# A change to a kernel

A Trainium2 kernel in Tile for eight cores. Each change is traced through the code before it is run; then its result is given, and at the end why.

## The inputs

From the reference program:

~~~python
D_MODEL = 1024
BATCH = 1
SEQ = 1024
DEPTH = 1
BRANCH_WIDTH = D_MODEL // 2
N_BRANCHES = 3
GM_CHUNK = 128
GM_GROUPS = 8
GM_GROUP_DIM = BRANCH_WIDTH // GM_GROUPS
DN_HEADS = 4
DN_HEAD_DIM = BRANCH_WIDTH // DN_HEADS
DN_CHUNK = 64
CONV_WIDTH = 4
SB_HEADS = 8
SB_HEAD_DIM = BRANCH_WIDTH // SB_HEADS
SB_BLOCK = 128
D_FF = 4 * D_MODEL
NORM_EPS = 1e-6
PROJ_SIZES = (BRANCH_WIDTH, BRANCH_WIDTH, BRANCH_WIDTH, BRANCH_WIDTH, BRANCH_WIDTH, BRANCH_WIDTH, DN_HEADS, DN_HEADS, BRANCH_WIDTH, BRANCH_WIDTH, BRANCH_WIDTH, N_BRANCHES * D_MODEL)
P_IN = 9 * BRANCH_WIDTH + 2 * DN_HEADS + N_BRANCHES * D_MODEL
kernel_name = "hybrid_gated_gmlp_deltanet_stickbreaking"
_drawn_inputs = setup_float32
def setup_float32(seed: int = 0) -> dict:
    key = jax.random.key(0)
    ks = jax.random.split(key, 16)
    f32 = jnp.float32
    nrm = lambda k, shp: jax.random.normal(k, shp, f32)
    x = nrm(ks[0], (BATCH, SEQ, D_MODEL))
    norm_g = 1.0 + 0.05 * nrm(ks[1], (DEPTH, 4, D_MODEL))
    w_in = nrm(ks[2], (DEPTH, D_MODEL, P_IN)) * D_MODEL ** -0.5
    b_in = 0.01 * nrm(ks[3], (DEPTH, P_IN))
    sgu_ln_g = 1.0 + 0.05 * nrm(ks[4], (DEPTH, BRANCH_WIDTH))
    sgu_ln_b = 0.01 * nrm(ks[5], (DEPTH, BRANCH_WIDTH))
    w_spatial = nrm(ks[6], (DEPTH, GM_GROUPS, GM_CHUNK, GM_CHUNK)) * GM_CHUNK ** -0.5
    b_spatial = 1.0 + 0.05 * nrm(ks[7], (DEPTH, GM_GROUPS, GM_CHUNK))
    conv_w = nrm(ks[8], (DEPTH, CONV_WIDTH, 3 * BRANCH_WIDTH)) * CONV_WIDTH ** -0.5
    a_log = jnp.log(jax.random.uniform(ks[9], (DEPTH, DN_HEADS), f32, 1.0, 16.0))
    dt = jnp.exp(jax.random.uniform(ks[10], (DEPTH, DN_HEADS), f32, float(np.log(1e-3)), float(np.log(1e-1))))
    dt_bias = dt + jnp.log(-jnp.expm1(-dt))
    dn_norm_g = 1.0 + 0.05 * nrm(ks[11], (DEPTH, DN_HEAD_DIM))
    w_branch = nrm(ks[12], (DEPTH, N_BRANCHES, BRANCH_WIDTH, D_MODEL)) * BRANCH_WIDTH ** -0.5
    w_out = nrm(ks[13], (DEPTH, D_MODEL, D_MODEL)) * D_MODEL ** -0.5
    w_ff1 = nrm(ks[14], (DEPTH, D_MODEL, D_FF)) * D_MODEL ** -0.5
    w_ff2 = nrm(ks[15], (DEPTH, D_FF, D_MODEL)) * D_FF ** -0.5
    return {"x": x, "norm_g": norm_g, "w_in": w_in, "b_in": b_in,
            "sgu_ln_g": sgu_ln_g, "sgu_ln_b": sgu_ln_b, "w_spatial": w_spatial, "b_spatial": b_spatial,
            "conv_w": conv_w, "a_log": a_log, "dt_bias": dt_bias, "dn_norm_g": dn_norm_g,
            "w_branch": w_branch, "w_out": w_out, "w_ff1": w_ff1, "w_ff2": w_ff2}
def setup_float32(seed=0):
    import zlib
    import numpy as np
    out = dict(_drawn_inputs(seed))
    spreads = {}
    factors = {'b_in': 4.605, 'sgu_ln_g': 4.056, 'sgu_ln_b': 8.0, 'b_spatial': 2.834, 'dn_norm_g': 2.815}
    for name, (base, spread) in spreads.items():
        noise = np.random.default_rng([zlib.crc32(name.encode()), seed]).standard_normal(out[name].shape)
        drawn = base * np.exp(spread * noise) if base else spread * noise
        out[name] = jnp.asarray(drawn.astype(out[name].dtype))
    for name, factor in factors.items():
        out[name] = (out[name] * factor).astype(out[name].dtype)
    return out
def setup_inputs():
    return {k: jnp.asarray(v).astype(jnp.bfloat16) for k, v in setup_float32(0).items()}
~~~

## The kernel

This version passes the check below.

~~~python
import numpy as np
import ml_dtypes
import concourse.bass as bass
import concourse.tile as tile
from concourse import mybir
BF = mybir.dt.bfloat16
F32 = mybir.dt.float32
AF = mybir.ActivationFunctionType
OP = mybir.AluOpType
AX = mybir.AxisListType
CORES = ("core_a", "core_b", "hbm")
GROUPS = [list(range(8))]
EPS = 1e-6
def input_shard_spec():
    return {
        "x": (None, CORES, None),
        "w_spatial": (None, CORES, None, None),
        "b_spatial": (None, CORES, None),
        "sgu_ln_g": (None, CORES),
        "sgu_ln_b": (None, CORES),
    }
def _consts():
    i = np.arange(128)
    ident = np.eye(128)
    up_incl = (i[:, None] <= i[None, :]) * 1.0
    up_strict = (i[:, None] < i[None, :]) * 1.0
    lo_strict = (i[:, None] > i[None, :]) * 1.0
    lo_incl = (i[:, None] >= i[None, :]) * 1.0
    ones = np.ones((128, 128))
    mats = [ident, up_incl, up_strict, lo_strict, lo_incl, ones]
    for b in range(7):
        jj, ii = i[:, None], i[None, :]
        m = ((jj >> (b + 1)) == (ii >> (b + 1))) & (((ii >> b) & 1) == 1) & (((jj >> b) & 1) == 0)
        mats.append(m * 1.0)
    cb = np.concatenate(mats, axis=1).astype(np.float32)
    eh = np.zeros((128, 128), np.float32)
    for r in range(8):
        for p in range(128):
            if r // 2 == p // 32:
                eh[r, p] = 1.0 / 128
    cf = np.concatenate([up_incl, ones, eh], axis=1).astype(np.float32)
    return cb, cf
def kernel(tc, ins, outs):
    nc = tc.nc
    x, norm_g, w_in, b_in = ins["x"], ins["norm_g"], ins["w_in"], ins["b_in"]
    out = outs[0]
    cb_np, cf_np = _consts()
    cb_d = nc.inline_tensor(cb_np.astype(ml_dtypes.bfloat16), name="cstb")
    cf_d = nc.inline_tensor(cf_np, name="cstf")
    pid = nc.sync.partition_id()
    head = pid // 2
    half = pid % 2
    pidv = nc.vector.partition_id()
    headv = pidv // 2
    import contextlib
    with contextlib.ExitStack() as es:
        cp = es.enter_context(tc.sbuf_pool(name="cp", bufs=1))
        wp = es.enter_context(tc.sbuf_pool(name="wring", bufs=5))
        tp = es.enter_context(tc.sbuf_pool(name="tmp", bufs=2))
        ps = es.enter_context(tc.psum_pool(name="ps", bufs=1))
        def T(shape, dt=BF, name=None, **k):
            return cp.tile(shape, dt, name=name, **k)
        def bank(i, dt=F32):
            return ps.tile([128, 512 if dt == F32 else 1024], dt, name=f"B{i}", tag=f"B{i}")
        phases = {}
        marks = []
        def late(i):
            tc.add_manual_dep(i.ins, marks[0].ins.name, mybir.DependencyInfo(mybir.DependencyClass.NoSync, mybir.DependencyReason.DATA), reason="not before its operands are loaded")
        def A(ph, o, i, f, **k):
            r = nc.scalar.activation(o, i, f, **k)
            phases.setdefault(ph, []).append(r)
            return r
        def qt(shape, dt, name, tag="qa", bufs=4):
            return tp.tile(shape, dt, name=name, tag=tag, bufs=bufs)
        wv = w_in[0].rearrange("(kt p) c -> p kt c", p=128)
        bi = b_in[0]
        ld = nc.sync.dma_start
        ls = nc.scalar.dma_start
        cb = T([128, cb_np.shape[1]], name="cb")
        cf = T([128, cf_np.shape[1]], F32, name="cf")
        g0c = T([128, 8], name="g0c")
        g2c = T([128, 8], name="g2c")
        xo = T([128, 1024], name="xo")
        wtm = T([128, 8, 136], name="wtm", tag="wtm")
        wg = [T([128, 8, 128], name=f"wg{g}", tag=f"wg{g}") for g in range(4)]
        wz = T([128, 8, 64], name="wz")
        wg.append(wz)
        def sec(dst, off, w, idx, mul):
            ld(out=dst, in_=wv[:, :, bass.ds(idx * mul + off, w)])
        nc.scalar.dma_start(out=cb[:, 0:128], in_=cb_d[:, 0:128])
        nc.scalar.dma_start(out=g0c[:], in_=norm_g[0, 0].rearrange("(kt p) -> p kt", p=128))
        ld(out=xo[:], in_=x[0])
        bcol = T([128, 5], name="bcol")
        pidp = nc.scalar.partition_id()
        headp = pidp // 2
        sec(wtm[:, :, 0:64], 512, 64, pid, 64)
        sec(wtm[:, :, 64:128], 4104, 64, pid, 64)
        ld(out=wtm[:, :, 128:136], in_=wv[:, :, 3072:3080])
        sec(wg[0][:], 1024, 128, head, 128)
        sec(wg[1][:], 1536, 128, head, 128)
        sec(wg[2][:, :, 0:64], 3080, 64, pid, 64)
        sec(wg[2][:, :, 64:128], 2048, 64, pid, 64)
        sec(wg[3][:, :, 0:64], 3592, 64, pid, 64)
        sec(wg[3][:, :, 64:128], 0, 64, pid, 64)
        sec(wz[:], 2560, 64, pid, 64)
        brow = T([1, 136], name="brow")
        ls(out=brow[:, 0:64], in_=bi[bass.ds(pidp * 64 + 512, 64)].unsqueeze(0))
        ls(out=brow[:, 64:128], in_=bi[bass.ds(pidp * 64 + 4104, 64)].unsqueeze(0))
        ls(out=brow[:, 128:136], in_=bi[3072:3080].unsqueeze(0))
        def cbm(k):
            return cb[:, k * 128:(k + 1) * 128]
        ident, up_incl, up_strict, lo_strict, lo_incl, ones = [cbm(k) for k in range(6)]
        lev = [cbm(6 + b) for b in range(7)]
        Uf, onesf, eh = cf[:, 0:128], cf[:, 128:256], cf[:, 256:384]
        ones1 = cb[0:1, 5 * 128:6 * 128]
        junk = T([128, 1024], name="junk")
        mhalf = T([128, 1], F32, name="mhalf")
        nc.vector.memset(mhalf[:], -0.5)
        def powm(o, i, cols):
            nc.gpsimd.tensor_tensor(o, i, mhalf[:].to_broadcast([128, cols]) if cols > 1 else mhalf[:], OP.pow)
        def rstd(o, i, scale):
            nc.vector.tensor_scalar(o, i, scale, EPS, OP.mult, OP.add)
            powm(o, o, 1)
        ssx = T([128, 1], F32, name="ssx")
        nc.scalar.activation(junk[:], xo[:], AF.Square, accum_out=ssx[:])
        rstd(ssx[:], ssx[:], 1.0 / 1024)
        xn = T([128, 1024], name="xn", tag="nwT")
        nc.vector.tensor_scalar(xn[:], xo[:], ssx[:], None, OP.mult)
        hTo = [T([128, 512], name=f"hTo{i}") for i in range(2)]
        hTT = [T([128, 8, 512], name=f"hT{i}", tag=f"hT{i}") for i in range(2)]
        allst = T([128, 8, 48], F32, name="allst")
        yr = [T([128, 512], name=f"yr{b}") for b in range(3)]
        ssr = T([8, 128], F32, name="ssr")
        cc_cm = tc.collective(replica_groups=GROUPS, shared_outs=[hTT[0][:], hTT[1][:], allst[:], yr[0][:], yr[1][:], yr[2][:], ssr[:]], sems=6)
        cc = cc_cm.__enter__()
        inc_h = [None] * 2
        for i in range(2):
            p = bank(i, BF)
            for k in range(4):
                kk = i * 4 + k
                nc.tensor.transpose(p[:, k * 128:(k + 1) * 128], xn[:, kk * 128:(kk + 1) * 128], ident)
            nc.vector.tensor_mul(hTo[i][:].rearrange("p (a b) -> p a b", a=4), p[:, 0:512].rearrange("p (a b) -> p a b", a=4),
                                 g0c[:, i * 4:i * 4 + 4].unsqueeze(2).to_broadcast([128, 4, 128]))
            inc_h[i] = cc.remote_dma_broadcast_einops(hTT[i][:], hTo[i][:], remote_sem=cc.sems[4 + i], repeat="R p f -> S p R f")
        dtb = T([128, 1], name="dtb")
        alg = T([128, 1], name="alg")
        ls(out=cf[:], in_=cf_d[:, :])
        ls(out=cb[:, 128:], in_=cb_d[:, 128:])
        ls(out=dtb[:], in_=ins["dt_bias"][0, bass.ds(headp, 1)].partition_broadcast(128))
        ls(out=alg[:], in_=ins["a_log"][0, bass.ds(headp, 1)].partition_broadcast(128))
        for (off, idx, mul, w, p0, c) in [(1024, headp, 128, 128, 0, 0), (1536, headp, 128, 128, 0, 1),
                                          (3080, pidp, 64, 64, 0, 2), (2048, pidp, 64, 64, 64, 2),
                                          (3592, pidp, 64, 64, 0, 3), (0, pidp, 64, 64, 64, 3),
                                          (2560, pidp, 64, 64, 0, 4)]:
            ls(out=bcol[p0:p0 + w, c:c + 1], in_=bi[bass.ds(idx * mul + off, w)].unsqueeze(1))
        cwq = T([128, 4], name="cwq")
        cwk = T([128, 4], name="cwk")
        cwv = T([128, 4], name="cwv")
        cw = ins["conv_w"][0].rearrange("j c -> c j")
        ls(out=cwq[:], in_=cw[bass.ds(headp * 128, 128), :])
        ls(out=cwk[:], in_=cw[bass.ds(headp * 128 + 512, 128), :])
        ls(out=cwv[64:128, :], in_=cw[bass.ds(pidp * 64 + 1024, 64), :])
        dng = T([64, 1], name="dng")
        ld(out=dng[:], in_=ins["dn_norm_g"][0, bass.ds(half * 64, 64)].unsqueeze(1))
        wsp = T([128, 128], name="wsp")
        ld(out=wsp[:], in_=ins["w_spatial"][0, 0])
        bsp = T([1, 128], name="bsp")
        ld(out=bsp[:], in_=ins["b_spatial"][0, 0].unsqueeze(0))
        lng = T([128, 1], name="lng")
        ld(out=lng[64:128, :], in_=ins["sgu_ln_g"][0].unsqueeze(1))
        lnb = T([128, 64], name="lnb")
        ld(out=lnb[:], in_=ins["sgu_ln_b"][0].partition_broadcast(128))
        ld(out=g2c[:], in_=norm_g[0, 2].rearrange("(kt p) -> p kt", p=128))
        bgate = T([6, 512], name="bgate")
        ld(out=bgate[:], in_=bi[4616:7688].rearrange("(a b) -> a b", a=6))
        for i in range(2):
            cc.wait_inc(cc.sems[4 + i], inc_h[i], acquire=[hTT[i][:]])
        wgate = []
        for c in range(6):
            w = wp.tile([128, 8, 512], BF, name="wr", tag="wr")
            if c == 0:
                nc.vector.tensor_copy(w[0:1, 0, 0:1], hTT[0][0:1, 0, 0:1])
            ld(out=w[:], in_=wv[:, :, 4616 + c * 512:4616 + (c + 1) * 512])
            wgate.append(w)
        dq = T([128, 4, 128], name="dq")
        dk = T([128, 4, 128], name="dk")
        dv = T([128, 4, 64], name="dv")
        for (d, c, p0, w) in ((dq, cwq, 0, 128), (dk, cwk, 0, 128), (dv, cwv, 64, 64)):
            for j in range(4):
                nc.gpsimd.tensor_scalar(d[p0:p0 + w, j, :], ident[p0:p0 + w, p0:p0 + w], c[p0:p0 + w, j:j + 1], 1.0, OP.mult, OP.mult)
        av = T([128, 8, 64], F32, name="av")
        cv = T([128, 8, 64], name="cv")
        bd = T([128, 8, 8], F32, name="bd")
        stat = T([128, 8, 6], F32, name="stat")
        for n in range(8):
            p = bank([2, 3, 6, 7][n % 4])
            for k in range(8):
                nc.tensor.matmul(p[:, 0:136], lhsT=hTT[k // 4][:, n, (k % 4) * 128:(k % 4) * 128 + 128], rhs=wtm[:, k, :], start=(k == 0), stop=False)
            nc.tensor.matmul(p[:, 0:136], lhsT=ones1, rhs=brow[:], start=False, stop=True)
            A(0, av[:, n, :], p[:, 0:64], AF.Gelu)
            mk = nc.vector.tensor_copy(bd[:, n, :], p[:, 128:136])
            nc.vector.tensor_copy(cv[:, n, :], p[:, 64:128])
            marks.append(mk)
        beta = T([128, 8], F32, name="beta")
        dec = T([128, 8], F32, name="dec")
        nc.vector.tensor_copy(dec[:].unsqueeze(2), bd[:, :, bass.ds(headv + 4, 1)])
        nc.vector.tensor_copy(beta[:].unsqueeze(2), bd[:, :, bass.ds(headv, 1)])
        A(0, beta[:], beta[:], AF.Tanh, scale=0.5)
        nc.vector.tensor_scalar(beta[:], beta[:], 0.5, 0.5, OP.mult, OP.add)
        sm = T([128, 8], F32, name="sm")
        g8 = T([128, 8], F32, name="g8")
        al = T([128, 1], F32, name="al")
        nc.vector.tensor_scalar(dec[:], dec[:], dtb[:], None, OP.add)
        nc.vector.scalar_tensor_tensor(sm[:], dec[:], -1.0, dec[:], OP.mult, OP.min)
        A(1, sm[:], sm[:], AF.Exp)
        A(1, al[:], alg[:], AF.Exp)
        A(2, sm[:], sm[:], AF.Ln, bias=1.0)
        nc.vector.tensor_scalar(al[:], al[:], -1.0, None, OP.mult)
        nc.vector.scalar_tensor_tensor(g8[:], dec[:], 0.0, sm[:], OP.max, OP.add)
        nc.vector.tensor_scalar(g8[:], g8[:], al[:], None, OP.mult)
        pg = bank(2)
        nc.tensor.matmul(pg[:, 0:8], lhsT=Uf, rhs=g8[:], start=True, stop=True, skip_group_check=True)
        nc.tensor.matmul(pg[:, 8:16], lhsT=onesf, rhs=g8[:], start=True, stop=True, skip_group_check=True)
        gc = T([128, 16], F32, name="gc")
        nc.vector.tensor_copy(gc[:], pg[:, 0:16])
        eg = T([128, 8], F32, name="eg")
        et = T([128, 8], F32, name="et")
        egl = T([128, 8], F32, name="egl")
        nc.vector.tensor_sub(et[:], gc[:, 8:16], gc[:, 0:8])
        A(3, eg[:], gc[:, 0:8], AF.Exp)
        A(3, egl[:], gc[:, 8:16], AF.Exp)
        A(3, et[:], et[:], AF.Exp)
        for n in range(8):
            nc.vector.bn_stats(stat[:, n, :], av[:, n, :])
        inc_st = cc.remote_dma_broadcast_einops(allst[:], stat[:].rearrange("p a b -> p (a b)"), remote_sem=cc.sems[0], repeat="R p f -> S p R f")
        pT = [T([128, 1027], name=f"pT{g}", tag=f"pT{g}") for g in range(2)]
        pT2 = T([128, 1027], name="pT2", tag="pT2")
        cqT = T([64, 1024], name="cqT", tag="cqT")
        ckT = T([64, 1024], name="ckT", tag="ckT")
        uT = T([128, 1024], name="uT", tag="uT")
        zT = T([64, 1024], name="zT", tag="zT")
        for t in (pT[0], pT[1], pT2):
            nc.vector.memset(t[:, 0:3], 0.0)
        gi = [0]
        zbs = []
        def mmgroup(g, th):
            M = 128 if g < 4 else 64
            sl = slice(th * 512, th * 512 + 512)
            sl3 = slice(th * 512 + 3, th * 512 + 515)
            p = bank(4 + gi[0] % 2)
            gi[0] += 1
            for k in range(8):
                nc.tensor.matmul(p[0:M, :].rearrange("p (a b) -> p a b", a=4), lhsT=wg[g][:, k, :], rhs=hTT[k // 4][:, th * 4:th * 4 + 4, (k % 4) * 128:(k % 4 + 1) * 128],
                                 start=(k == 0), stop=(k == 7))
            if g < 2:
                nc.scalar.activation(pT[g][:, sl3], p[:], AF.Identity, bias=bcol[:, g:g + 1])
            elif g == 2:
                nc.vector.tensor_scalar(pT2[64:128, sl3], p[64:128], bcol[64:128, 2:3], None, OP.add)
                nc.vector.tensor_scalar(cqT[:, sl], p[0:64], bcol[0:64, 2:3], 0.125, OP.add, OP.mult)
            elif g == 3:
                nc.vector.tensor_scalar(ckT[:, sl], p[0:64], bcol[0:64, 3:4], None, OP.add)
                nc.vector.tensor_scalar(uT[64:128, sl], p[64:128], bcol[64:128, 3:4], None, OP.add)
            else:
                zb = qt([64, 512], F32, "zb")
                nc.vector.tensor_scalar(zb[:], p[0:64], bcol[0:64, 4:5], None, OP.add)
                zbs.append(zb)
        for g in (0, 1, 2):
            mmgroup(g, 0)
        DT = T([128, 8, 128], name="DT", tag="DT")
        for hh in range(2):
            s = slice(hh * 4, hh * 4 + 4)
            gb = qt([128, 4, 128], F32, "gb")
            nc.gpsimd.tensor_copy(gb[:], g8[:, s].unsqueeze(2).to_broadcast([128, 4, 128]))
            p = bank(2 + hh)
            for j in range(4):
                nc.tensor.matmul(p[:, j * 128:(j + 1) * 128], lhsT=gb[:, j, :], rhs=Uf, start=True, stop=True, skip_group_check=True)
            dif = qt([128, 4, 128], F32, "dif")
            for j in range(4):
                n = hh * 4 + j
                nc.vector.tensor_scalar(dif[:, j, :], p[:, j * 128:(j + 1) * 128], gc[:, n:n + 1], 0.0, OP.subtract, OP.min)
            A(3, DT[:, s, :], dif[:], AF.Exp)
            nc.gpsimd.tensor_mul(DT[:, s, :], DT[:, s, :], up_incl.unsqueeze(1).to_broadcast([128, 4, 128]))
        chT = T([128, 8, 4, 128], name="chT", tag="chT")
        kbt = T([128, 8, 128], name="kbt", tag="kbt")
        ktt = T([128, 8, 128], name="ktt")
        vbt = T([128, 8, 64], name="vbt")
        AT = T([128, 8, 128], name="AT", tag="AT")
        QKT = T([128, 8, 128], name="QKT")
        ssk = T([128, 8, 2], F32, name="ssk")
        scv = T([128, 6, 8], F32, name="scv")
        Ms = {}
        def conv(th):
            b0 = 2 * th
            s = slice(th * 4, th * 4 + 4)
            cs = tp.tile([128, 4, 320], BF, name="cs", tag="cs", bufs=2)
            for j4 in range(4):
                n = th * 4 + j4
                p = bank(b0 + j4 % 2)
                for (c0, c1, src, dd, p0) in ((0, 128, pT[0], dq, 0), (128, 256, pT[1], dk, 0), (256, 320, pT2, dv, 64)):
                    for j in range(4):
                        nc.tensor.matmul(p[:, c0:c1], lhsT=src[p0:128, n * 128 + j:n * 128 + j + 128], rhs=dd[p0:128, j, :], start=(j == 0), stop=(j == 3), skip_group_check=True)
                t = qt([128, 320], F32, "cth", "cth", 2)
                A(3, t[:], p[:, 0:320], AF.Tanh, scale=0.5)
                nc.vector.scalar_tensor_tensor(cs[:, j4, :], t[:], 1.0, p[:, 0:320], OP.add, OP.mult)
                sq = qt([128, 128], BF, "sq", "sq", 2)
                for a in range(2):
                    nc.vector.scalar_tensor_tensor(sq[:], cs[:, j4, a * 128:(a + 1) * 128], 0.25, cs[:, j4, a * 128:(a + 1) * 128], OP.mult, OP.mult, accum_out=ssk[:, n, a:a + 1])
            r = ssk[:, s, :]
            nc.vector.tensor_scalar(r, r, EPS, None, OP.add)
            powm(r.rearrange("p a b -> p (a b)"), r.rearrange("p a b -> p (a b)"), 8)
            v = [scv[:, i, s] for i in range(6)]
            nc.vector.tensor_scalar(v[0], ssk[:, s, 1], 0.5, None, OP.mult)
            nc.vector.tensor_scalar(v[2], ssk[:, s, 0], 0.5 * 128 ** -0.5, None, OP.mult)
            nc.vector.tensor_mul(v[1], v[0], beta[:, s])
            nc.vector.tensor_mul(v[3], v[2], eg[:, s])
            nc.vector.tensor_mul(v[4], v[1], eg[:, s])
            nc.vector.tensor_mul(v[5], v[0], et[:, s])
            bc = lambda a, w: a.unsqueeze(2).to_broadcast([128, 4, w])
            tk = tp.tile([128, 4, 4, 128], BF, name="tk", tag="tk", bufs=1)
            qq, k2, v2 = cs[:, :, 0:128], cs[:, :, 128:256], cs[:, :, 256:320]
            for i, src in enumerate((k2, k2, qq, qq)):
                nc.vector.tensor_mul(tk[:, :, i, :], src, bc(v[i], 128))
            for pr in range(2):
                pp = bank(b0 + pr, BF)
                for j2 in range(2):
                    for j in range(4):
                        q = j2 * 4 + j
                        nc.tensor.transpose(pp[:, q * 128:(q + 1) * 128], tk[:, pr * 2 + j2, j, :], ident)
                n0 = th * 4 + pr * 2
                nc.scalar.copy(chT[:, n0:n0 + 2].rearrange("p a b c -> p (a b c)"), pp[:])
            pa, pq = bank(b0), bank(b0 + 1)
            for j in range(4):
                n = th * 4 + j
                nc.tensor.matmul(pa[:, j * 128:(j + 1) * 128], lhsT=chT[:, n, 0, :], rhs=chT[:, n, 1, :], start=True, stop=True, skip_group_check=True)
            for j in range(4):
                n = th * 4 + j
                nc.tensor.matmul(pq[:, j * 128:(j + 1) * 128], lhsT=chT[:, n, 0, :], rhs=chT[:, n, 2, :], start=True, stop=True, skip_group_check=True)
            nc.vector.tensor_mul(AT[:, s, :], pa[:].rearrange("p (a b) -> p a b", a=4), DT[:, s, :])
            nc.vector.tensor_mul(QKT[:, s, :], pq[:].rearrange("p (a b) -> p a b", a=4), DT[:, s, :])
            for b in range(7):
                m = tp.tile([128, 4, 128], BF, name="Ms", tag=f"Ms{th}", bufs=2)
                nc.gpsimd.tensor_mul(m[:], AT[:, s, :], lev[b].unsqueeze(1).to_broadcast([128, 4, 128]))
                Ms[th, b] = m
                if b == 1:
                    nc.gpsimd.tensor_mul(kbt[:, s, :], k2, bc(v[4], 128))
                if b == 2:
                    nc.gpsimd.tensor_mul(ktt[:, s, :], k2, bc(v[5], 128))
                if b == 3:
                    nc.vector.scalar_tensor_tensor(vbt[:, s, :], v2, 0.5, bc(beta[:, s], 64), OP.mult, OP.mult)
        Xs = [T([128, 4, 128], name=f"X{h}") for h in range(2)]
        Ys = [T([128, 4, 128], name=f"Y{h}") for h in range(2)]
        idb = ident.unsqueeze(1).to_broadcast([128, 4, 128])
        def level(h, b):
            sz = 1 << b
            X, Y, M = Xs[h], Ys[h], Ms[h, b]
            pt = bank(2 * h)
            for j in range(4):
                nc.tensor.matmul(pt[:, j * 128:(j + 1) * 128], lhsT=M[:, j, :], rhs=(X[:, j, :] if b else ident), start=True, stop=True, skip_group_check=True)
            pt3 = pt[:].rearrange("p (a b) -> p a b", a=4)
            if b == 0:
                nc.vector.tensor_sub(X[:], idb, pt3)
                nc.gpsimd.tensor_sub(Y[:], idb, M[:])
                return
            Tt = qt([128, 4, 128], BF, "Tt", f"Tt{h}", 1)
            nc.scalar.copy(Tt[:], pt3)
            pxy = bank(2 * h + 1)
            v4 = lambda t, w: t[:].rearrange("p c (g two s) -> p c g two s", two=2, s=sz)[:, :, :, w, :]
            po = lambda a, j: pxy[:, a * 256 + j * 64:a * 256 + (j + 1) * 64].rearrange("p (g s) -> p g s", s=sz)
            pall = lambda a: pxy[:, a * 256:(a + 1) * 256].rearrange("p (c g s) -> p c g s", c=4, s=sz)
            if b < 6:
                for j in range(4):
                    nc.tensor.matmul(po(0, j), lhsT=Y[:, j, :], rhs=v4(Tt, 0)[:, j], start=True, stop=True, skip_group_check=True)
            for j in range(4):
                nc.tensor.matmul(po(1, j), lhsT=Tt[:, j, :], rhs=v4(Y, 1)[:, j], start=True, stop=True, skip_group_check=True)
            if b < 6:
                nc.vector.tensor_sub(v4(X, 0), v4(X, 0), pall(0))
            nc.vector.tensor_sub(v4(Y, 1), v4(Y, 1), pall(1))
        nwT = T([128, 8, 128], name="nwT", tag="nwT")
        def nw(h):
            p = bank(2 * h)
            for j in range(4):
                nc.tensor.matmul(p[:, j * 128:(j + 1) * 128], lhsT=kbt[:, h * 4 + j, :], rhs=Ys[h][:, j, :], start=True, stop=True, skip_group_check=True)
            nc.scalar.activation(nwT[:, h * 4:h * 4 + 4, :], p[:].rearrange("p (a b) -> p a b", a=4), AF.Copy, scale=-1.0)
        Sf = T([128, 64], F32, name="Sf")
        dng2 = T([64, 1], F32, name="dng2")
        yb = T([64, 1024], name="yb", tag="wg1")
        ssb = T([1, 1024], F32, name="ssb", tag="x1")
        Sb = [None]
        def step(n):
            h, j = divmod(n, 4)
            p = bank(0)
            nc.tensor.matmul(p[:, 0:64], lhsT=Ys[h][:, j, :], rhs=vbt[:, n, :], start=True, stop=(n == 0), skip_group_check=True)
            if n:
                nc.tensor.matmul(p[:, 0:64], lhsT=nwT[:, n, :], rhs=Sb[0][:], start=False, stop=True, skip_group_check=True)
            vn = tp.tile([128, 64], BF, name="vn", tag="vn")
            nc.vector.tensor_copy(vn[:], p[:, 0:64])
            Sn = None
            if n < 7:
                nc.tensor.matmul(p[:, 64:128], lhsT=ktt[:, n, :], rhs=vn[:], start=True, stop=True, skip_group_check=True)
                Sn = tp.tile([128, 64], BF, name="Sn", tag="Sn")
                if n:
                    nc.vector.scalar_tensor_tensor(Sn[:], Sf[:], egl[:, n:n + 1], p[:, 64:128], OP.mult, OP.add)
                    nc.vector.scalar_tensor_tensor(Sf[:], Sf[:], egl[:, n:n + 1], p[:, 64:128], OP.mult, OP.add)
                else:
                    nc.vector.tensor_copy(Sn[:], p[:, 64:128])
                    nc.vector.tensor_copy(Sf[:], p[:, 64:128])
            po = bank(1)
            osl = po[0:64, 0:128]
            if n:
                nc.tensor.matmul(osl, lhsT=Sb[0][:], rhs=chT[:, n, 3, :], start=True, stop=False, skip_group_check=True)
            nc.tensor.matmul(osl, lhsT=vn[:], rhs=QKT[:, n, :], start=(n == 0), stop=True, skip_group_check=True)
            Sb[0] = Sn
            sl = slice(n * 128, n * 128 + 128)
            osq = tp.tile([64, 128], BF, name="osq", tag="osq")
            nc.scalar.activation(osq[:], osl, AF.Square)
            nc.tensor.matmul(po[0:1, 128:256], lhsT=ones[0:64, 0:1], rhs=osq[:], start=True, stop=True, skip_group_check=True)
            nc.vector.scalar_tensor_tensor(yb[:, sl], osl, dng2[:], zT[:, sl], OP.mult, OP.mult)
            nc.scalar.copy(ssb[:, sl], po[0:1, 128:256])
        conv(0)
        for g in (0, 1, 2):
            mmgroup(g, 1)
        conv(1)
        for th in range(2):
            mmgroup(3, th)
        for b in range(7):
            for h in range(2):
                level(h, b)
        for h in range(2):
            nw(h)
        late(nc.vector.tensor_scalar(dng2[:], dng[:], 0.5, None, OP.mult))
        for th in range(2):
            mmgroup(4, th)
        for th in range(2):
            zt = qt([64, 512], F32, "zt")
            A(5, zt[:], zbs[th][:], AF.Tanh, scale=0.5)
            nc.vector.scalar_tensor_tensor(zT[:, th * 512:(th + 1) * 512], zt[:], 1.0, zbs[th][:], OP.add, OP.mult)
        for n in range(8):
            step(n)
        osb = T([64, 1024], name="osb", tag="wg0")
        zi = [0]
        zrow = T([1, 64], name="zrow")
        nc.vector.memset(zrow[:], 0.0)
        def zbank():
            zi[0] += 1
            return bank(4 + zi[0] % 2)
        def attention(th):
            nb = 4 * (th + 1)
            tend = 512 * (th + 1)
            ph = 3 if th else 5
            ng = nb // 4
            rt = [T([128, 4, 512], F32, name=f"at{i}", tag=f"s{i if th else 1}") for i in range(ng)]
            et_ = [T([128, 4, 512], F32, name=f"ae{i}", tag=f"s{2 + i if th else 3}") for i in range(ng)]
            info = []
            for b in reversed(range(nb)):
                t0 = max(128 * b, 512 * th)
                N = tend - t0
                r, e = rt[b // 4][:, b % 4, 0:N], et_[b // 4][:, b % 4, 0:N]
                p = zbank()
                nc.tensor.matmul(p[:, 0:N], lhsT=ckT[:, b * 128:(b + 1) * 128], rhs=cqT[:, t0:tend], start=True, stop=True)
                nc.scalar.activation(r, p[:, 0:N], AF.Relu, scale=-1.0, bias=40.0)
                A(ph, e, r, AF.Exp, scale=-1.0, bias=40.0)
                info.append((b, t0, N, r, e))
            lbs = {}
            o = None
            for (b, t0, N, r, e) in info:
                diag = 128 * b >= 512 * th
                A(ph + 1, e, e, AF.Ln, bias=1.0)
                lb = tp.tile([128, 512], BF, name="lb", tag=f"lb{b}", bufs=1)
                if diag:
                    nc.gpsimd.tensor_mul(lb[:, 0:128], e[:, 0:128], up_strict)
                    if N > 128:
                        nc.gpsimd.tensor_copy(lb[:, 128:N], e[:, 128:N])
                else:
                    nc.gpsimd.tensor_copy(lb[:, 0:N], e)
                nc.gpsimd.tensor_add(r, r, e)
                lbs[b] = (lb, t0)
            for (b, t0, N, r, e) in info:
                diag = 128 * b >= 512 * th
                c = zbank()
                nmm = [(ones, lbs[bb][0], lbs[bb][1]) for bb in range(nb - 1, b, -1)]
                nmm.insert(0, (lo_strict, lbs[b][0], t0))
                for i, (l, rr, rt0) in enumerate(nmm):
                    nc.tensor.matmul(c[:, rt0 - t0:N], lhsT=l, rhs=rr[:, 0:tend - rt0], start=(i == 0), stop=(i == len(nmm) - 1), skip_group_check=True)
                nc.vector.tensor_add(r, r, c[:, 0:N])
                wt = et_[b // 4][:, b % 4, :].bitcast(BF)
                A(ph + 2, wt[:, 0:N], r, AF.Exp, scale=-1.0, bias=40.0)
                if diag:
                    nc.gpsimd.tensor_mul(wt[:, 0:128], wt[:, 0:128], up_strict)
                if o is None:
                    o = bank(6)
                    nc.tensor.matmul(o[0:64, :], lhsT=zrow[:], rhs=cqT[0:1, 0:512], start=True, stop=False, skip_group_check=True)
                c0 = t0 - 512 * th
                nc.tensor.matmul(o[0:64, c0:512], lhsT=cv[:, b, :], rhs=wt[:, 0:N], start=False, stop=(b == 0), skip_group_check=True)
            nc.vector.tensor_copy(osb[:, 512 * th:tend], o[0:64, :])
        attention(1)
        attention(0)
        gtt = [T([128, 2, 512], name=f"gt{b}", tag=f"pT{b}" if b < 2 else "pT2") for b in range(3)]
        for c in range(6):
            p = bank(7)
            for k in range(8):
                nc.tensor.matmul(p[:], lhsT=hTo[k // 4][:, (k % 4) * 128:(k % 4 + 1) * 128], rhs=wgate[c][:, k, :], start=(k == 0), stop=False)
            nc.tensor.matmul(p[:], lhsT=ident[0:6, c:c + 1].to_broadcast([6, 128]), rhs=bgate[:], start=False, stop=True)
            A([3, 3, 5, 5, 7, 7][c], gtt[c // 2][:, c % 2, :], p[:], AF.Tanh, scale=0.5)
        cc.wait_inc(cc.sems[0], inc_st, acquire=[allst[:]])
        WT = T([128, 128], name="WT")
        late(nc.gpsimd.tensor_mul(wsp[:], wsp[:], lo_incl))
        p = bank(2, BF)
        nc.tensor.transpose(p[:, 0:128], wsp[:], ident)
        nc.vector.tensor_copy(WT[:], p[:, 0:128])
        BA = T([128, 128], F32, name="BA")
        p = bank(3)
        nc.tensor.matmul(p[64:128, 0:128], lhsT=lnb[:], rhs=WT[:], start=True, stop=False)
        nc.tensor.matmul(p[64:128, 0:128], lhsT=ones1[:, 0:64], rhs=bsp[:], start=False, stop=True)
        nc.vector.tensor_copy(BA[64:128], p[64:128, 0:128])
        mv = T([128, 8, 2], F32, name="mv")
        rl = T([128, 8], F32, name="rl")
        vh = T([128, 8, 64], name="vh")
        agg = qt([128, 8, 8, 6], F32, "agg", "qb", 1)
        nc.gpsimd.tensor_copy(agg[:], allst[:].rearrange("p r (n s) -> p n r s", n=8))
        for n in range(8):
            nc.vector.bn_aggr(mv[:, n, :], agg[:, n].rearrange("p r s -> p (r s)"))
        nc.vector.tensor_scalar(rl[:], mv[:, :, 1], EPS, None, OP.add)
        powm(rl[:], rl[:], 8)
        for n in range(8):
            nc.vector.tensor_scalar(vh[:, n, :], av[:, n, :], mv[:, n, 0:1], rl[:, n:n + 1], OP.subtract, OP.mult)
        t1s = tp.tile([128, 1024], F32, name="t1s", tag="tk", bufs=1)
        ya = T([128, 1024], name="ya", tag="wg2")
        A(3.5, uT[64:128, :], uT[64:128, :], AF.Gelu)
        for hh in range(2):
            p = bank(2 + hh)
            for j in range(4):
                nc.tensor.matmul(p[64:128, j * 128:(j + 1) * 128], lhsT=vh[:, hh * 4 + j, :], rhs=WT[:], start=True, stop=True, skip_group_check=True)
            t1 = t1s[:, hh * 512:(hh + 1) * 512]
            nc.vector.scalar_tensor_tensor(t1[64:128].rearrange("p (a b) -> p a b", a=4), p[64:128].rearrange("p (a b) -> p a b", a=4), lng[64:128, 0:1],
                                           BA[64:128].unsqueeze(1).to_broadcast([64, 4, 128]), OP.mult, OP.add)
            nc.vector.tensor_mul(ya[64:128, hh * 512:(hh + 1) * 512], t1[64:128], uT[64:128, hh * 512:(hh + 1) * 512])
        wbr = [None] * 3
        for b in (0, 2, 1):
            w = wp.tile([128, 4, 1024], BF, name="wr", tag="wr")
            src = ins["w_branch"][0, b].rearrange("(r q c) d -> r c q d", r=8, q=4, c=16)
            for r in range(8):
                ld(out=w[16 * r:16 * r + 16], in_=src[r])
            wbr[b] = w
        g1b = T([128, 1024], name="g1b", tag="wtm")
        g3b = T([128, 1024], name="g3b", tag="wg3")
        ld(out=g1b[:], in_=norm_g[0, 1].partition_broadcast(128))
        ld(out=g3b[:], in_=norm_g[0, 3].partition_broadcast(128))
        wout = []
        for c in range(2):
            w = T([128, 8, 512], name=f"wo{c}", tag=f"hT{c}")
            ld(out=w[:], in_=ins["w_out"][0].rearrange("(kt p) c -> p kt c", p=128)[:, :, c * 512:(c + 1) * 512])
            wout.append(w)
        wf1, wf2 = [], []
        SL = {2: 1, 3: 3, 4: 0, 5: 2}
        for c in range(8):
            w = T([128, 8, 512], name=f"wf{c}", tag=f"s{SL[c]}") if c in SL else wp.tile([128, 8, 512], BF, name="wr", tag="wr")
            ld(out=w[:], in_=ins["w_ff1"][0].rearrange("(kt p) c -> p kt c", p=128)[:, :, c * 512:(c + 1) * 512])
            wf1.append(w)
        sqd = T([128, 1], F32, name="sqd")
        nc.vector.memset(sqd[:], 1.0)
        A(9, sqd[:], sqd[:], AF.Sqrt)
        pat = "R (q c) (S t) -> S (R c) (q t)"
        sz_ = dict(q=4, c=16, t=128)
        inc_a = cc.remote_dma_broadcast_einops(yr[0][:], ya[64:128, :], remote_sem=cc.sems[1], rearrange=pat, sizes=sz_)
        inc_c = cc.remote_dma_broadcast_einops(yr[2][:], osb[:], remote_sem=cc.sems[2], rearrange=pat, sizes=sz_)
        inc_b = cc.remote_dma_broadcast_einops(yr[1][:], yb[:], remote_sem=cc.sems[3], rearrange=pat, sizes=sz_)
        inc_b += cc.remote_dma_broadcast_einops(ssr[:], ssb[:], remote_sem=cc.sems[3], rearrange="R p (S t) -> S (R p) t")
        cc.wait_inc(cc.sems[1], inc_a, acquire=[yr[0][:]])
        cc.wait_inc(cc.sems[2], inc_c, acquire=[yr[2][:]])
        cc.wait_inc(cc.sems[3], inc_b, acquire=[yr[1][:], ssr[:]])
        cc_cm.__exit__(None, None, None)
        FT = {1: "hT0", 3: "hT1"}
        for c in range(8):
            w = T([128, 4, 1024], name=f"wf2{c}", tag=FT[c]) if c in FT else wp.tile([128, 4, 1024], BF, name="wr", tag="wr")
            ld(out=w[:], in_=ins["w_ff2"][0, c * 512:(c + 1) * 512, :].rearrange("(kt p) c -> p kt c", p=128))
            wf2.append(w)
        p = bank(0)
        nc.tensor.matmul(p[:, 0:128], lhsT=eh[0:8, :], rhs=ssr[:], start=True, stop=True)
        rsb = T([128, 128], F32, name="rsb")
        nc.vector.tensor_scalar(rsb[:], p[:, 0:128], EPS, None, OP.add)
        A(9, rsb[:], rsb[:], AF.Sqrt)
        nc.vector.reciprocal(rsb[:], rsb[:])
        ybn = qt([128, 4, 128], BF, "ybn", "Tt0", 1)
        nc.vector.tensor_mul(ybn[:], yr[1][:].rearrange("p (q t) -> p q t", q=4), rsb[:].unsqueeze(1).to_broadcast([128, 4, 128]))
        lhs = [yr[0][:].rearrange("p (q t) -> p q t", q=4), ybn[:], yr[2][:].rearrange("p (q t) -> p q t", q=4)]
        mx = T([128, 1024], name="mx", tag="cqT")
        prev = [None, None]
        for b in (0, 2, 1):
            for c in range(2):
                p = bank({0: 4, 2: 2, 1: 6}[b] + c)
                for q in range(4):
                    nc.tensor.matmul(p[:], lhsT=lhs[b][:, q, :], rhs=wbr[b][:, q, c * 512:(c + 1) * 512], start=(q == 0), stop=(q == 3))
                m = qt([128, 512], F32, "m")
                nc.vector.scalar_tensor_tensor(m[:], gtt[b][:, c, :], 1.0, p[:], OP.add, OP.mult)
                if prev[c] is not None:
                    dst = mx[:, c * 512:(c + 1) * 512] if b == 1 else m[:]
                    nc.vector.tensor_add(dst, prev[c][:], m[:])
                prev[c] = m
        mxT = T([128, 8, 128], name="mxT", tag="ckT")
        for c in range(2):
            p = bank(c, BF)
            for k in range(4):
                nc.tensor.transpose(p[:, k * 128:(k + 1) * 128], mx[:, c * 512 + k * 128:c * 512 + (k + 1) * 128], ident)
            nc.scalar.activation(mxT[:, c * 4:c * 4 + 4, :].rearrange("p a b -> p (a b)"), p[:, 0:512], AF.Copy, scale=0.5)
        pm = [bank(4), bank(5)]
        for c in range(2):
            for k in range(8):
                nc.tensor.matmul(pm[c][:], lhsT=mxT[:, k, :], rhs=wout[c][:, k, :], start=(k == 0), stop=(k == 7))
        s2 = T([128, 8], F32, name="sms")
        def sumsq(pp, col):
            for c in range(2):
                nc.scalar.activation(junk[:, c * 512:(c + 1) * 512], pp[c], AF.Square, accum_out=s2[:, col + c:col + c + 1])
            nc.vector.tensor_add(s2[:, col:col + 1], s2[:, col:col + 1], s2[:, col + 1:col + 2])
        sumsq([pm[0][:], pm[1][:]], 0)
        rstd(s2[:, 0:1], s2[:, 0:1], 1.0 / 1024)
        x1 = T([128, 1024], F32, name="x1", tag="x1")
        x1b = T([128, 1024], name="x1b", tag="uT")
        h2T = T([128, 8, 128], name="h2T", tag="kbt")
        for c in range(2):
            sl = slice(c * 512, c * 512 + 512)
            t = qt([128, 512], F32, "t3")
            nc.vector.scalar_tensor_tensor(t[:], pm[c][:], s2[:, 0:1], g1b[:, sl], OP.mult, OP.mult)
            nc.vector.tensor_add(x1b[:, sl], t[:], xo[:, sl])
            nc.gpsimd.tensor_add(x1[:, sl], t[:], xo[:, sl])
            p = bank(c, BF)
            for k in range(4):
                nc.tensor.transpose(p[:, k * 128:(k + 1) * 128], x1b[:, c * 512 + k * 128:c * 512 + (k + 1) * 128], ident)
            nc.vector.tensor_mul(h2T[:, c * 4:c * 4 + 4, :], p[:, 0:512].rearrange("p (a b) -> p a b", a=4), g2c[:, c * 4:c * 4 + 4].unsqueeze(2).to_broadcast([128, 4, 128]))
        f1T = T([128, 32, 128], name="f1T", tag="chT")
        pf = [bank(6), bank(7)]
        def ff2(c):
            for jj in range(4):
                kk = c * 4 + jj
                for c2 in range(2):
                    nc.tensor.matmul(pf[c2][:], lhsT=f1T[:, kk, :], rhs=wf2[c][:, jj, c2 * 512:(c2 + 1) * 512], start=(kk == 0), stop=(kk == 31))
        for c in range(8):
            p = bank(c % 4)
            for jj in range(4):
                for k in range(8):
                    nc.tensor.matmul(p[:, jj * 128:(jj + 1) * 128], lhsT=wf1[c][:, k, jj * 128:(jj + 1) * 128], rhs=h2T[:, k, :], start=(k == 0), stop=(k == 7), skip_group_check=True)
            rl1 = qt([128, 512], BF, "rl1", f"Tt{c % 2}", 1)
            nc.scalar.activation(rl1[:], p[:], AF.Relu)
            nc.vector.tensor_mul(f1T[:, c * 4:c * 4 + 4, :].rearrange("p a b -> p (a b)"), rl1[:], rl1[:])
            if c:
                ff2(c - 1)
            if c == 1:
                sumsq([x1[:, 0:512], x1[:, 512:1024]], 2)
                nc.vector.tensor_scalar(s2[:, 2:3], s2[:, 2:3], 1.0 / 1024, EPS, OP.mult, OP.add)
                nc.vector.reciprocal(s2[:, 2:3], s2[:, 2:3])
                nc.vector.scalar_tensor_tensor(s2[:, 3:4], s2[:, 2:3], 1.0 / 1024, s2[:, 2:3], OP.mult, OP.mult)
        ff2(7)
        sumsq([pf[0][:], pf[1][:]], 4)
        nc.vector.tensor_scalar(s2[:, 4:5], s2[:, 4:5], s2[:, 3:4], EPS, OP.mult, OP.add)
        powm(s2[:, 4:5], s2[:, 4:5], 1)
        nc.vector.tensor_mul(s2[:, 4:5], s2[:, 4:5], s2[:, 2:3])
        fo = T([128, 1024], name="fo", tag="zT")
        for c in range(2):
            sl = slice(c * 512, c * 512 + 512)
            t2 = qt([128, 512], F32, "t2")
            nc.vector.scalar_tensor_tensor(t2[:], pf[c][:], s2[:, 4:5], g3b[:, sl], OP.mult, OP.mult)
            nc.vector.tensor_add(fo[:, sl], t2[:], x1[:, sl])
        allo = [wp.tile([128, 8, 512], BF, name="wr", tag="wr") for _ in range(2)]
        with tc.collective(replica_groups=GROUPS, shared_outs=[a[:] for a in allo], sems=2) as cc:
            for c in range(2):
                inc = cc.remote_dma_broadcast_einops(allo[c][:], fo[:, c * 512:(c + 1) * 512], remote_sem=cc.sems[c], repeat="R p f -> S p R f")
                cc.wait_inc(cc.sems[c], inc, acquire=[allo[c][:]])
                nc.sync.dma_start(out=out[0].rearrange("(r p) d -> p r d", p=128)[:, :, c * 512:(c + 1) * 512], in_=allo[c][:])
        pk = sorted(phases)
        for a, b in zip(pk, pk[1:]):
            for i2 in phases[b]:
                for i1 in phases[a]:
                    tc.add_manual_dep(i2.ins, i1.ins.name, mybir.DependencyInfo(mybir.DependencyClass.NoSync, mybir.DependencyReason.DATA), reason="act table phase")
~~~

## The check

Each version is built for the chip and then run in the instruction-level simulator with its race detector on. The run must end, and the outputs must be finite and agree with the reference within bounds. A version can fail by a data race, a semaphore race, a deadlock, NaN or inf, wrong values, a read of memory that it has not written, or a refusal by the build. The simulator fills memory that was never written with NaN and refuses most reads of bytes that still belong to an earlier tile. Tile gives a tile its slot at its first write; tiles of one tag take their slots in the order in which the code first writes them, while other ready work may be reordered; a deadlock over slots is found when the kernel is built.

## Change 1, to the kernel above

~~~diff
--- before.py
+++ after.py
@@ -414,7 +414,7 @@
             osq = tp.tile([64, 128], BF, name="osq", tag="osq")
             nc.scalar.activation(osq[:], osl, AF.Square)
             nc.tensor.matmul(po[0:1, 128:256], lhsT=ones[0:64, 0:1], rhs=osq[:], start=True, stop=True, skip_group_check=True)
-            nc.vector.scalar_tensor_tensor(yb[:, sl], osl, dng2[:], zT[:, sl], OP.mult, OP.mult)
+            nc.vector.tensor_scalar(yb[:, sl], osl, dng2[:], None, OP.mult)
             nc.scalar.copy(ssb[:, sl], po[0:1, 128:256])
         conv(0)
         for g in (0, 1, 2):
@@ -430,12 +430,11 @@
         late(nc.vector.tensor_scalar(dng2[:], dng[:], 0.5, None, OP.mult))
         for th in range(2):
             mmgroup(4, th)
-        for th in range(2):
-            zt = qt([64, 512], F32, "zt")
-            A(5, zt[:], zbs[th][:], AF.Tanh, scale=0.5)
-            nc.vector.scalar_tensor_tensor(zT[:, th * 512:(th + 1) * 512], zt[:], 1.0, zbs[th][:], OP.add, OP.mult)
         for n in range(8):
             step(n)
+            if n % 4 == 3:
+                sl = slice((n - 3) * 128, (n + 1) * 128)
+                nc.vector.tensor_mul(yb[:, sl], yb[:, sl], zT[:, sl])
         osb = T([64, 1024], name="osb", tag="wg0")
         zi = [0]
         zrow = T([1, 64], name="zrow")
@@ -443,7 +442,8 @@
         def zbank():
             zi[0] += 1
             return bank(4 + zi[0] % 2)
-        def attention(th):
+        at = {}
+        def att_z(th):
             nb = 4 * (th + 1)
             tend = 512 * (th + 1)
             ph = 3 if th else 5
@@ -454,36 +454,39 @@
             for b in reversed(range(nb)):
                 t0 = max(128 * b, 512 * th)
                 N = tend - t0
-                r, e = rt[b // 4][:, b % 4, 0:N], et_[b // 4][:, b % 4, 0:N]
+                z, e = rt[b // 4][:, b % 4, 0:N], et_[b // 4][:, b % 4, 0:N]
                 p = zbank()
                 nc.tensor.matmul(p[:, 0:N], lhsT=ckT[:, b * 128:(b + 1) * 128], rhs=cqT[:, t0:tend], start=True, stop=True)
-                nc.scalar.activation(r, p[:, 0:N], AF.Relu, scale=-1.0, bias=40.0)
-                A(ph, e, r, AF.Exp, scale=-1.0, bias=40.0)
-                info.append((b, t0, N, r, e))
+                nc.vector.tensor_scalar(z, p[:, 0:N], -40.0, None, OP.max)
+                A(ph, e, z, AF.Exp, scale=-1.0)
+                info.append((b, t0, N, z, e))
+            at[th] = (info, et_)
+        def att_c(th):
+            nb = 4 * (th + 1)
+            tend = 512 * (th + 1)
+            ph = 3 if th else 5
+            info, et_ = at[th]
             lbs = {}
             o = None
-            for (b, t0, N, r, e) in info:
+            for (b, t0, N, z, e) in info:
                 diag = 128 * b >= 512 * th
                 A(ph + 1, e, e, AF.Ln, bias=1.0)
                 lb = tp.tile([128, 512], BF, name="lb", tag=f"lb{b}", bufs=1)
+                eng = nc.vector if (not diag and b % 2) else nc.gpsimd
+                eng.tensor_add(lb[:, 0:N], z, e)
                 if diag:
-                    nc.gpsimd.tensor_mul(lb[:, 0:128], e[:, 0:128], up_strict)
-                    if N > 128:
-                        nc.gpsimd.tensor_copy(lb[:, 128:N], e[:, 128:N])
-                else:
-                    nc.gpsimd.tensor_copy(lb[:, 0:N], e)
-                nc.gpsimd.tensor_add(r, r, e)
+                    nc.gpsimd.tensor_mul(lb[:, 0:128], lb[:, 0:128], up_strict)
                 lbs[b] = (lb, t0)
-            for (b, t0, N, r, e) in info:
+            for (b, t0, N, z, e) in info:
                 diag = 128 * b >= 512 * th
                 c = zbank()
                 nmm = [(ones, lbs[bb][0], lbs[bb][1]) for bb in range(nb - 1, b, -1)]
                 nmm.insert(0, (lo_strict, lbs[b][0], t0))
                 for i, (l, rr, rt0) in enumerate(nmm):
                     nc.tensor.matmul(c[:, rt0 - t0:N], lhsT=l, rhs=rr[:, 0:tend - rt0], start=(i == 0), stop=(i == len(nmm) - 1), skip_group_check=True)
-                nc.vector.tensor_add(r, r, c[:, 0:N])
+                nc.vector.tensor_add(z, e, c[:, 0:N])
                 wt = et_[b // 4][:, b % 4, :].bitcast(BF)
-                A(ph + 2, wt[:, 0:N], r, AF.Exp, scale=-1.0, bias=40.0)
+                A(ph + 2, wt[:, 0:N], z, AF.Exp, scale=-1.0)
                 if diag:
                     nc.gpsimd.tensor_mul(wt[:, 0:128], wt[:, 0:128], up_strict)
                 if o is None:
@@ -492,15 +495,25 @@
                 c0 = t0 - 512 * th
                 nc.tensor.matmul(o[0:64, c0:512], lhsT=cv[:, b, :], rhs=wt[:, 0:N], start=False, stop=(b == 0), skip_group_check=True)
             nc.vector.tensor_copy(osb[:, 512 * th:tend], o[0:64, :])
-        attention(1)
-        attention(0)
         gtt = [T([128, 2, 512], name=f"gt{b}", tag=f"pT{b}" if b < 2 else "pT2") for b in range(3)]
-        for c in range(6):
+        def gate(c):
             p = bank(7)
             for k in range(8):
                 nc.tensor.matmul(p[:], lhsT=hTo[k // 4][:, (k % 4) * 128:(k % 4 + 1) * 128], rhs=wgate[c][:, k, :], start=(k == 0), stop=False)
             nc.tensor.matmul(p[:], lhsT=ident[0:6, c:c + 1].to_broadcast([6, 128]), rhs=bgate[:], start=False, stop=True)
-            A([3, 3, 5, 5, 7, 7][c], gtt[c // 2][:, c % 2, :], p[:], AF.Tanh, scale=0.5)
+            A([3, 3, 3, 5, 5, 5][c], gtt[c // 2][:, c % 2, :], p[:], AF.Tanh, scale=0.5)
+        att_z(1)
+        for c in range(3):
+            gate(c)
+        att_c(1)
+        att_z(0)
+        for c in range(3, 6):
+            gate(c)
+        for th in range(2):
+            zt = qt([64, 512], F32, "zt")
+            A(5, zt[:], zbs[th][:], AF.Tanh, scale=0.5)
+            nc.vector.scalar_tensor_tensor(zT[:, th * 512:(th + 1) * 512], zt[:], 1.0, zbs[th][:], OP.add, OP.mult)
+        att_c(0)
         cc.wait_inc(cc.sems[0], inc_st, acquire=[allst[:]])
         WT = T([128, 128], name="WT")
         late(nc.gpsimd.tensor_mul(wsp[:], wsp[:], lo_incl))
@@ -534,6 +547,11 @@
             nc.vector.scalar_tensor_tensor(t1[64:128].rearrange("p (a b) -> p a b", a=4), p[64:128].rearrange("p (a b) -> p a b", a=4), lng[64:128, 0:1],
                                            BA[64:128].unsqueeze(1).to_broadcast([64, 4, 128]), OP.mult, OP.add)
             nc.vector.tensor_mul(ya[64:128, hh * 512:(hh + 1) * 512], t1[64:128], uT[64:128, hh * 512:(hh + 1) * 512])
+        wout = []
+        for c in range(2):
+            w = T([128, 8, 512], name=f"wo{c}", tag=f"hT{c}")
+            ld(out=w[:], in_=ins["w_out"][0].rearrange("(kt p) c -> p kt c", p=128)[:, :, c * 512:(c + 1) * 512])
+            wout.append(w)
         wbr = [None] * 3
         for b in (0, 2, 1):
             w = wp.tile([128, 4, 1024], BF, name="wr", tag="wr")
@@ -545,11 +563,6 @@
         g3b = T([128, 1024], name="g3b", tag="wg3")
         ld(out=g1b[:], in_=norm_g[0, 1].partition_broadcast(128))
         ld(out=g3b[:], in_=norm_g[0, 3].partition_broadcast(128))
-        wout = []
-        for c in range(2):
-            w = T([128, 8, 512], name=f"wo{c}", tag=f"hT{c}")
-            ld(out=w[:], in_=ins["w_out"][0].rearrange("(kt p) c -> p kt c", p=128)[:, :, c * 512:(c + 1) * 512])
-            wout.append(w)
         wf1, wf2 = [], []
         SL = {2: 1, 3: 3, 4: 0, 5: 2}
         for c in range(8):
~~~

### Trace

1. Inventory, in diff order.
- `step`: the write to `yb[:, sl]` loses its `zT[:, sl]` factor and becomes a `tensor_scalar` from bank 1 (`osl`) with `dng2[:]`.
- After `mmgroup(4, th)`: the block filling `zT` from `zbs` is removed. The `step` loop gains, at n = 3 and n = 7, `nc.vector.tensor_mul(yb[:, sl], yb[:, sl], zT[:, sl])`.
- `attention(th)` splits into `att_z(th)` and `att_c(th)`, joined by the dictionary `at`. The tags s0..s3, lb0..lb7 and banks 4, 5, 6 remain. `r` becomes `z`, a clamped score.
- `lb` is now `z + e`, on VectorE for some blocks and GpSimd for the others, then masked.
- The weights now come from `e + c`.
- Gate matmuls become `gate(c)` on bank 7, three after `att_z(1)` and three after `att_z(0)`, with phases 3,3,3,5,5,5.
- The `zt`/`zT` block reappears after `gate(5)` and before `att_c(0)`.
- The `wout` loads (tags hT0, hT1) move above the `wbr` loads.

2. The changed write in `step`. `osl = po[0:64, 0:128]` is fp32 PSUM, `dng2` is a [64, 1] fp32 SBUF scalar and `yb` is bf16 SBUF. There is one PSUM tensor input, so the rule of at most one holds. `dng2` is written by `late(nc.vector.tensor_scalar(dng2[:], dng[:], 0.5, ...))`, which stands before the step loop. That operand is in place.

3. The added multiply, run by hand. At n = 0, 1, 2 the test `n % 4 == 3` is false. At n = 3, `sl = slice(0, 512)`; `yb[:, 0:512]` has been written by steps 0 to 3, 128 columns each. At n = 7, `sl = slice(512, 1024)`, and steps 4 to 7 have filled it. So the `yb` half of the operands is sound. Question: who has written `zT[:, 0:512]` by then?

4. Every mention of `zT` in code order.
- `zT = T([64, 1024], name="zT", tag="zT")` only names the tile; no memset follows, since the memset loop covers `(pT[0], pT[1], pT2)`.
- `mmgroup(4, th)` takes the `else` branch and writes `zb`, appended to `zbs`; it does not write `zT`.
- The removed block held the only earlier write.
- The new multiplies at n = 3 and n = 7 read `zT`.
- Only then, after `att_z(1)`, gates 0 to 2, `att_c(1)`, `att_z(0)` and gates 3 to 5, comes `nc.vector.scalar_tensor_tensor(zT[:, th * 512:(th + 1) * 512], ...)`.
The read therefore precedes the first write in the code by a long stretch.

5. Could the scheduler move the `zT` write ahead of the multiply? Dependencies are taken from access history as instructions are traced. The multiply comes first, with no earlier writer, so it gets no dependency on a writer. The later write to the same columns becomes a write after a read and is held behind the multiply. Reordering of other ready work cannot invert that pair. Thus the multiply meets bytes that no instruction wrote under that name, on every schedule.

6. What those bytes are. The tag "zT" is used by `zT` and, much later, `fo`. `fo` is first written at the end of the kernel. No earlier tile of that tag exists to leave data behind. A slot is given at the first write, so at the read `zT` has no written contents; memory never written holds NaN. The failing access is itself a read of unwritten memory, ahead of any NaN reaching `out`.

7. The remaining score algebra. `z = max(p, -40)`, then `e = exp(-z)`, then `e = ln(1 + e)`, which is softplus(-z). `lb = z + e` is softplus(z). The old form gave `ln(1 + exp(min(p, 40)))` for `lb` and 40 + softplus(-p) for `r`. The new weight is `exp(-(e + c))`, the same value with the 40 cancelled. The values agree.

8. Operands in the split attention. `nc.vector.tensor_scalar(z, p[:, 0:N], -40.0, None, OP.max)` reads one PSUM tensor. `nc.vector.tensor_add(z, e, c[:, 0:N])` reads one SBUF and one PSUM. `eng.tensor_add(lb[:, 0:N], z, e)` reads SBUF only, so GpSimd is legal; on VectorE both inputs start at partition 0. For th = 1 the non-diagonal blocks are b = 0..3, so b = 1, 3 go to VectorE; for th = 0 all blocks are diagonal and go to GpSimd. `up_strict` is applied after the add on columns 0:128, matching the old mask.

9. Does `wt`, a bitcast of the `e` tile, clobber a later read? `wt[:, 0:N]` covers the first 2N bytes of the row that `e` held. The last read of that `e` is the `tensor_add(z, e, c)` feeding the very exponential that writes `wt`. The data chain orders them.

10. Slots and banks. `att_z(0)` takes `at0` on s1 and `ae0` on s3 after `att_c(1)` has been written out, so all users of the th = 1 tiles there precede it in the code. Gates alone use bank 7 in that span, attention alternates 4 and 5, and `o` is bank 6. `zt` takes slots of "qa", four buffers, with two still held by `zbs`; no other "qa" tile is first written between, so two remain.

11. Phase order. Gates 0 to 2 are phase 3 with `att_z(1)`; `att_c(1)` uses 4 and 5; `att_z(0)`, gates 3 to 5 and the `zt` tanh are phase 5; `att_c(0)` uses 6 and 7. Phase 3.5, the Gelu on `uT`, needs only `mmgroup(3, th)`. No edge runs backwards through these data. `gate(0)` also frees the ring slot that the sixth `wgate` load waits for, without needing a later load.

12. Moved `wout` loads. They replace `hT0` and `hT1`, whose last readers are `mmgroup(4, 1)` and its predecessors, all earlier in the code. The `wbr` loads behind them on the sync queue wait on gates, which need no `wout`. Nothing circular shows.

13. Weighing. One fault is certain on every schedule: the n = 3 multiply reads `zT[:, 0:512]` before any write to `zT`, and the n = 7 multiply repeats it on 512:1024. NaN would follow through `yb`, but the unwritten read comes first. Rejection of the slotless tile while building is a lesser possibility, since the printed code does not show that behaviour. The forecast is failure by a read of memory that was never written.

Verdict before the run: it reads memory that it has not written, or goes out of bounds (chance of passing: 3 in 100).

### Result

The version read memory that it had not written, or went out of bounds.

~~~text
concourse.bass_interp.WorkerFailure: Worker process crashed during simulation: 1 (exit code 1), 2 (exit code 1), 3 (exit code 1), 4 (exit code 1), 5 (exit code 1), 6 (exit code 1), 7 (exit code 1), 8 (exit code 1)
Worker 1 raised RuntimeError: Attempt to read data for sbuf tensor zT_390 (id: 71) accessed memory that's uninitialized
(The other workers' errors are in this exception's `raised`, and on stderr.)
~~~

## Trying a fix

Step 4 found this. The message's sbuf tensor zT_390 is the tile `zT`, uninitialized for the multiplies at n = 3 and n = 7. Each half's multiply must follow that half's `zT` write; placed in the `zt` loop, it keeps the tanh deferred.

~~~diff
--- before.py
+++ after.py
@@ -433,7 +433,4 @@
         for n in range(8):
             step(n)
-            if n % 4 == 3:
-                sl = slice((n - 3) * 128, (n + 1) * 128)
-                nc.vector.tensor_mul(yb[:, sl], yb[:, sl], zT[:, sl])
         osb = T([64, 1024], name="osb", tag="wg0")
         zi = [0]
@@ -514,4 +511,5 @@
             A(5, zt[:], zbs[th][:], AF.Tanh, scale=0.5)
             nc.vector.scalar_tensor_tensor(zT[:, th * 512:(th + 1) * 512], zt[:], 1.0, zbs[th][:], OP.add, OP.mult)
+            nc.vector.tensor_mul(yb[:, th * 512:(th + 1) * 512], yb[:, th * 512:(th + 1) * 512], zT[:, th * 512:(th + 1) * 512])
         att_c(0)
         cc.wait_inc(cc.sems[0], inc_st, acquire=[allst[:]])
~~~

All eight steps fill `yb` before the two multiplies, each of which follows the write of its own 512 columns of `zT`, and `inc_b` sends `yb` later. No tile or slot is added. The product is rounded to bf16 twice, a small error. What remains is a fault in the split attention or gate phases that the first one hid; their operands and slot order recount cleanly, so a pass is likely. Chance of passing: 90 in 100.

The patched version passed the check.

The run confirms that with each multiply behind the write of its half of `zT` the check passes; the patched version was not run on a chip. The patch cures the fault and keeps the deferred tanh, the split attention and the moved gates. It gives up only multiplying inside the `step` loop. One multiply over all 1024 columns just before `att_c(0)` would also fit the code; no run tested that.

## Why change 1 failed

The rule, from the check's own statement: a version can fail by a read of memory that it has not written. Before the change the block that filled `zT` from `zbs` stood ahead of the step loop, so each `step(n)` read columns already written.

On a chip the misplaced multiply would take whatever SBUF held, and no later line applies the true `zT`, so `yb` would be wrong. This follows from the code; it was not run.

The trace in hindsight. The forecast was right. Step 4 decided it, listing every mention of `zT` and finding the read ahead of the only write; step 5 closed the escape that reordering might invert the pair. The first result settles the doubt left in step 13: the build accepted the tile, and the simulator refused the read. The trace named no second fault, and none showed: the patched version passed with the split attention, the moved gates and the moved `wout` loads in place.

To carry over. When a change moves the block that fills a tile later in the code, list every read of that tile, including reads the same change adds, and check that each still stands after the write for the same columns.
